# A change to a kernel

A Trainium2 kernel in raw Bass. Each change is traced through the code before it is run; then its result is given, and at the end why.

## The inputs

From the reference program:

~~~python
D_MODEL = 1024
BATCH = 1
SEQ = 512
DEPTH = 2
N_MIXERS = 4
HEAD_DIM = 64
ROPE_THETA = 10000.0
NORM_EPS = 1e-6
PLE_DIM = 256
Q_BLOCK = 128
NEG_INF = -1e30
DIFF_HEADS = D_MODEL // (2 * HEAD_DIM)
DIFF_VDIM = 2 * HEAD_DIM
DIFF_IN = 4 * DIFF_HEADS * HEAD_DIM + DIFF_HEADS * DIFF_VDIM
DIFF_OUT = DIFF_HEADS * DIFF_VDIM
DIFF_LAMBDA_STD = 0.1
NSA_HEADS = D_MODEL // HEAD_DIM
NSA_GROUPS = 4
NSA_CMP_LEN = 32
NSA_CMP_STRIDE = 16
NSA_CMP_HIDDEN = 128
NSA_SLC_BLOCK = 64
NSA_TOPN = 16
NSA_N_LOCAL = 2
NSA_WINDOW = 512
NSA_Q_CHUNK = 16
NSA_FORCE_BONUS = 1e4
NSA_IN = NSA_HEADS * HEAD_DIM + 6 * NSA_GROUPS * HEAD_DIM + 3 * NSA_HEADS
NSA_OUT = NSA_HEADS * HEAD_DIM
MOBA_HEADS = D_MODEL // HEAD_DIM
MOBA_BLOCK = 256
MOBA_TOPK = 3
MOBA_Q_CHUNK = 8
MOBA_IN = 3 * MOBA_HEADS * HEAD_DIM
MOBA_OUT = MOBA_HEADS * HEAD_DIM
DIL_PATTERNS = ((128, 1), (512, 4), (2048, 16))
DIL_HEADS = 8
DIL_Q_BLOCK = 64
DIL_IN = len(DIL_PATTERNS) * 3 * DIL_HEADS * HEAD_DIM
~~~

The reference program's inputs, by name, type and shape:

~~~text
x: float32 [1, 512, 1024]
p: float32 [2, 1, 512, 256]
positions: int32 [1, 512]
norm_gains: float32 [2, 4, 1024]
ple_norm_g: float32 [2, 1024]
ple_gate_w: float32 [2, 1024, 1024]
ple_proj_w: float32 [2, 256, 1024]
ffn_w_up: float32 [2, 1024, 5632]
ffn_conv_w: float32 [2, 3, 5632]
ffn_conv_b: float32 [2, 5632]
ffn_w_down: float32 [2, 2816, 1024]
diff_w_in: float32 [1, 1024, 3072]
diff_w_out: float32 [1, 1024, 1024]
diff_lam_q1: float32 [1, 64]
diff_lam_k1: float32 [1, 64]
diff_lam_q2: float32 [1, 64]
diff_lam_k2: float32 [1, 64]
diff_subln_g: float32 [1, 128]
nsa_w_in: float32 [1, 1024, 2608]
nsa_w_out: float32 [1, 1024, 1024]
nsa_ck_pos: float32 [1, 32, 64]
nsa_ck_w1: float32 [1, 32, 64, 128]
nsa_ck_w2: float32 [1, 128, 64]
nsa_cv_pos: float32 [1, 32, 64]
nsa_cv_w1: float32 [1, 32, 64, 128]
nsa_cv_w2: float32 [1, 128, 64]
moba_w_in: float32 [0, 1024, 3072]
moba_w_out: float32 [0, 1024, 1024]
dil_w_in: float32 [0, 1024, 4608]
dil_w_out: float32 [0, 512, 1024]
~~~

## The kernel

This version passes the check below. Parts that the changes do not touch are left out, as marked.

~~~python
from contextlib import ExitStack, contextmanager
import math
import numpy as np
import concourse.bass as bass
import concourse.mybir as mybir
F32 = mybir.dt.float32
F32R = mybir.dt.float32r
BF16 = mybir.dt.bfloat16
I32 = mybir.dt.int32
ALU = mybir.AluOpType
ACT = mybir.ActivationFunctionType
AX = mybir.AxisListType
P = 128
SEQ = 512
D = 1024
TT = SEQ // P
KT = D // P
HEAD = 64
# ... lines 19 to 27 left out
GROUPS = 4
GHEADS = D // HEAD // GROUPS
# ... lines 30 to 41 left out
for _name, _n in (("v", 8), ("qk", 2 * DIFF_HEADS), ("out0", 8), ("up0", 2 * FT), ("down0", FT),
                  ("gate0a", 4), ("ple0", 2), ("gate0b", 4),
                  ("cmp", GROUPS), ("branch", 1), ("group", 4 * GROUPS), ("out1", 8), ("up1", 2 * FT),
# ... lines 45 to 57 left out
class Chain:
    def __init__(self, engine, sem):
        self.engine, self.sem, self.base, self.n = engine, sem, 0, 0
    def step(self, ins):
        ins.then_inc(self.sem, 1)
        self.n += 1
    def link(self, ins):
        self.step(ins)
        self.engine.wait_ge(self.sem, self.base + self.n)
    def wait(self, last):
        self.engine.wait_ge(self.sem, self.base + self.n - last)
    @contextmanager
    def loop(self, start, end, per):
        before = self.base + self.n
        with self.engine.Fori(start, end) as i:
            self.base, self.n = before + per * (i - start), 0
            yield i
            assert self.n == per, (self.n, per)
        self.base, self.n = before + per * (end - start), 0
def trunk(nc, x_in, w_in, const_in, gain_in, conv_in, subln_in, lam_in, pos_in, pT_in, w1_in,
          cpos_in, w2_in, out):
    ctx = ExitStack()
    with ctx:
# ... lines 81 to 114 left out
        cst = sb("cst", [P, 3, TT * GHEADS])
# ... lines 116 to 132 left out
        keep1 = [("oT1_hi", [P, KT, SEQ], F32R), ("oT1_lo", [P, KT, SEQ], F32R),
                 ("kcmp", [P, GROUPS, N_PAD], F32), ("kc_hi", [P, GROUPS, N_PAD], F32R),
                 ("kc_lo", [P, GROUPS, N_PAD], F32R), ("Vblk", [P, GROUPS, GHEADS * HEAD], F32),
                 ("gates", [P, TT, 3 * D // HEAD], F32)]
        (oT1_hi, oT1_lo, kcmp, kc_hi, kc_lo, Vblk, gates, w1k, w1v, KR, VR, hid_k, hid_v, w2, cbias, gT, ksh, kt1, kt2) = overlay(
            *keep1, ("w1k", [P, CMP_LEN // 2, CMP_HIDDEN], F32), ("w1v", [P, CMP_LEN // 2, CMP_HIDDEN], F32),
            ("KR", [P, GROUPS + 1, SEQ], F32), ("VR", [P, GROUPS + 1, SEQ], F32),
            ("hid_k", [P, GROUPS, N_PAD], F32), ("hid_v", [P, GROUPS, N_PAD], F32),
            ("w2", [P, 2, HEAD], F32), ("cbias", [P, 2], F32), ("gT", [P, SEQ], F32),
            ("ksh", [HEAD, SEQ], F32), ("kt1", [HEAD, SEQ], F32), ("kt2", [HEAD, SEQ], F32))
        (_, _, _, _, _, _, _, cm, Vg, vT, Kh, Kl, Q0, Q1, Q2, Q3, gp, gpT, sc, pc, pcT, oc,
         og) = overlay(
            *[("again_" + n, s, d) for n, s, d in keep1],
            ("cm", [P, 2, TT * N_PAD], F32),
            ("Vg", [P, TT, P + HEAD], F32), ("vT", [P, SEQ], F32),
            ("Kh", [P, 2, SEQ], F32R), ("Kl", [P, 2, SEQ], F32R),
            ("Q0", [P, SEQ], F32R), ("Q1", [P, SEQ], F32R), ("Q2", [P, SEQ], F32R), ("Q3", [P, SEQ], F32R),
            ("gp", [P, 2, 2, SEQ], F32), ("gpT", [P, 2, 2, SEQ], F32),
            ("sc", [P, TT, GHEADS, N_PAD], F32), ("pc", [P, TT, GHEADS, N_PAD], F32),
            ("pcT", [P, TT, P], F32), ("oc", [P, TT, GHEADS, HEAD], F32),
            ("og", [P, TT, P], F32))
        Q = [Q0, Q1, Q2, Q3]
        gsh, gt1 = xn[:, 0:SEQ], xn[:, SEQ:2 * SEQ]
        rot = [y0[:, 2, :], y0[:, 3, :], vT[:, :]]
        opair = y0
        banks_a = ctx.enter_context(nc.psum_tensor("banks_a", [P, 4, 512], F32))
        banks_b = ctx.enter_context(nc.psum_tensor("banks_b", [P, 4, 512], F32))
        A, B = [banks_a[:, n, :] for n in range(4)], [banks_b[:, n, :] for n in range(4)]
        names = """
        x_in0 x_in1 x_in2 x_in3 consts_in gain_in gpost_in conv_in lamv_in pos_in sub_in
        w_in0 w_in1 w_hi_done w_lo_done units_done tile_done
        consts_ready ang_ready rope_in rope_tab lam_sum lam_exp lam_ready start_done
        std_done xn_done xT_done nhi_done nlo_done x_updated
        y0_done ystd_done v_done
        rope_done scores_done negmax_done probs_done mix_done mixT_done ovar_done orinv_done pT_done pv_done
        oraw_done onrm_done oT_done oThi_done oTlo_done
# ... lines 169 to 175 stand in the diff
        out_done chain_act chain_dve chain_pool
        """.split()
        S = {n: ctx.enter_context(nc.semaphore(n)) for n in names}
        block = ctx.enter_context(nc.Block())
        def tok(t):
            return slice(t * P, (t + 1) * P)
        def side(m):
            return slice(m * HEAD, (m + 1) * HEAD)
        def xT_banks(q, t):
            return ((A[0], A[1]), (A[2], A[3]), (B[0], B[1]), (B[2], B[3]))[t] if q == 0 else (B[0], B[1])
        def normed(q, t):
            return xn0[:, t, :] if q == 0 else xn[:, :]
        @block.sync
        def _(sp):
            for t in range(TT):
                sp.dma_start(x[:, t, :], x_in[:, t, :]).then_inc(S[f"x_in{t}"], 16)
                if t < RAW:
                    sp.dma_start(w_raw[t][:, :], w_in[t, :, :]).then_inc(S[f"w_in{t}"], 16)
            with sp.Fori(1, UNITS // RAW) as i:
                for r in range(RAW):
# ... lines 196 to 206 left out
        def _(pool):
            chain = Chain(pool, S["chain_pool"])
            link = chain.link
            for n, c in enumerate((-0.5, 1.5)):
                link(pool.memset(coef[:, n, :], c))
            def low(k, slot, u1):
                pool.wait_ge(S["w_hi_done"], u1)
                pool.tensor_tensor(w_lo[slot][:, :], w_raw[k % RAW][:, :], w_hi[slot][:, :].bitcast(F32),
                                   ALU.subtract).then_inc(S["w_lo_done"], 1)
# ... lines 216 to 222 left out
            def o_rinv(h):
                pool.wait_ge(S["ovar_done"], h + 1)
                v, e, y = osum[:, 0, :], osum[:, 1, :], osum[:, 2, :]
                link(pool.tensor_tensor(v, v, coef[:, 0, :], ALU.mult))
                for n in range(NEWTON):
                    link(pool.tensor_tensor(e, y, y, ALU.mult))
                    link(pool.tensor_tensor(e, e, v, ALU.mult))
                    link(pool.tensor_tensor(e, e, coef[:, 1, :], ALU.add))
                    last = pool.tensor_tensor(y, y, e, ALU.mult)
# ... lines 232 to 236 left out
            with chain.loop(0, (DIFF_HEADS - 2) // 2, 2 * 4 * NEWTON) as i:
# ... lines 238 to 246 left out
        def _(act):
            chain = Chain(act, S["chain_act"])
            link = chain.link
            def signal(ins, name, value):
                ins.then_inc(S[name], 1)
                act.wait_ge(S[name], value)
            def w_high(u, i=0, per=0):
# ... lines 254 to 258 left out
                act.activation(w_hi[u % RING][:, :], w_raw[u % RAW][:, :], ACT.Copy).then_inc(S["w_hi_done"], 1)
# ... lines 260 to 267 left out
            def nT_high(q, t):
                for b, bank in enumerate(xT_banks(q, t)):
                    act.wait_ge(S["xT_done"], 8 * q + 2 * t + b + 1)
                    signal(act.activation(nT_hi[:, 4 * b:4 * b + 4, tok(t)],
                                          bank.rearrange("p (k n) -> p k n", k=4), ACT.Copy),
# ... lines 273 to 311 left out
            def mlp(layer, name):
                U = PLAN[name]
                def pair(i, p, peeled):
# ... lines 315 to 331 left out
                    signal(act.activation(hT_hi[:, bass.ds(j, 1), :].rearrange("p a n -> p (a n)"),
                                          y0[:, 2 + p, :], ACT.Copy), "hhi_done", FT * layer + j + 1)
                for p in range(2):
                    pair(0, p, True)
                with chain.loop(1, FT // 2, 0) as i:
                    for p in range(2):
                        pair(i, p, False)
            def embed(layer, q, phase):
# ... lines 340 to 343 left out
                signal(act.activation(pe_hi[:, :, :], pe_raw[:, :, :], ACT.Copy), "pehi_done", layer + 1)
# ... lines 345 to 421 left out
            def p_turned(h, qt):
# ... lines 423 to 426 left out
                signal(act.activation(pT[:, qt % 2, 0:n], A[2][:, 0:n], ACT.Copy), "pT_done", 4 * h + qt + 1)
            def o_out(h):
# ... lines 429 to 432 left out
                signal(act.activation(o_raw[:, :, :], A[3].rearrange("p (t n) -> p t n", t=TT), ACT.Copy),
# ... lines 434 to 438 left out
            def head(h, p, first=False, last=False, i=0, per=0, u=0):
# ... lines 440 to 442 left out
                if not first:
# ... lines 444 to 451 left out
                if not first:
# ... lines 453 to 460 left out
            head(0, 0, first=True, u=UH + 2)
            with chain.loop(0, (DIFF_HEADS - 2) // 2, 2) as i:
# ... lines 463 to 476 left out
            for dst, src in ((w1k[:, :, :], w1_in[0, :, :, :]), (w1v[:, :, :], w1_in[1, :, :, :]), (w2[:, :, :], w2_in),
                             (KR[:, GROUPS, 0:CMP_LEN], cpos_in[0, :, :]), (VR[:, GROUPS, 0:CMP_LEN], cpos_in[1, :, :])):
                act.dma_start(dst, src).then_inc(S["cmpw_in"], 16)
            gains(4, None)
            for g in range(GROUPS):
                w_high(PLAN["cmp"] + RING + g)
                act.activation(VR[0:HEAD, g, :], A[g][HEAD:P, :], ACT.Copy).then_inc(S["shifted_done"], 1)
                act.activation(VR[HEAD:P, g, 0:SEQ - 1], A[g][HEAD:P, 1:SEQ], ACT.Copy).then_inc(S["shifted_done"], 1)
                act.wait_ge(S["kr_done"], g + 1)
                act.activation(KR[HEAD:P, g, 0:SEQ - 1], KR[0:HEAD, g, 1:SEQ], ACT.Copy)\
                    .then_inc(S["shifted_done"], 1)
            w_high(PLAN["cmp"] + RING + GROUPS)
# ... lines 489 to 492 left out
            for kv, dst in enumerate((hid_k, hid_v)):
                link(act.activation(cbias[:, kv:kv + 1], A[kv][:, GROUPS * N_CMP:GROUPS * N_CMP + 1], ACT.Copy))
                signal(act.activation(dst[:, :, 0:N_CMP], A[kv][:, 0:GROUPS * N_CMP].rearrange("p (g n) -> p g n", g=GROUPS),
                                      ACT.Gelu_apprx_tanh, bias=cbias[:, kv:kv + 1]), "gelc_done", kv + 1)
            act.wait_ge(S["gatesT_done"], 1)
            link(act.activation(gates[:, :, :], A[3].rearrange("p (t n) -> p t n", t=TT)[:, :, 0:3 * D // HEAD],
                                ACT.Copy))
            act.wait_ge(S["kv_done"], 2)
            for m in range(2):
                chain.step(act.activation(kcmp[side(m), :, :], A[2][0:HEAD, 0:P].rearrange("p (g n) -> p g n", g=GROUPS),
                                          ACT.Copy))
            chain.wait(0)
            signal(act.activation(kc_hi[:, :, :], kcmp[:, :, :], ACT.Copy), "kchi_done", 1)
            for h in range(GHEADS):
                signal(act.activation(Vblk[32 * h:32 * h + 32, :, HEAD * h:HEAD * h + HEAD],
                                      A[2][0:N_PAD, P:P + GROUPS * HEAD].rearrange("p (g n) -> p g n", g=GROUPS),
                                      ACT.Copy), "kvc_done", h + 1)
            act.dma_start(cm[:, 0, :], const_in[:, C_CMP:C_ALL]).then_inc(S["cm_in"], 16)
            def goT_high(pair, m):
                act.wait_ge(S["goT_done"], pair + 1)
                signal(act.activation(oT1_hi[:, bass.ds(pair, 1), :].rearrange("p a n -> p (a n)"),
                                      A[2 + m], ACT.Copy), "goThi_done", pair + 1)
            def group(g, first, i=0, u=0, per=0):
                def step(h, k):
                    return 16 * g + 4 * h + k
                def gexps(h, k):
                    qt = ORDER[k]
                    n = (qt + 1) * P
                    for c in range(2):
                        act.wait_ge(S["gnegmax_done"], step(h, k) + 1)
                        if not (first and h == 0 and k < 2):
                            act.wait_ge(S["gT_done"], 2 * step(h, k) - 2)
                        signal(act.activation(gp[:, k % 2, c, 0:n], B[2 * (k % 2) + c][:, 0:n], ACT.Exp,
                                              bias=nm[:, qt, c:c + 1],
                                              accum_out=sums[:, h % 2, qt, c:c + 1]),
                               "gprobs_done", 2 * step(h, k) + c + 1)
                def gp_turned(h, k):
                    n = (ORDER[k] + 1) * P
                    act.wait_ge(S["gT_done"], 2 * step(h, k) + 1)
                    if not (first and h == 0 and k < 2):
                        act.wait_ge(S["gpv_done"], step(h, k) - 1)
                    signal(act.activation(gpT[:, k % 2, 0, 0:n], A[2][:, 0:n], ACT.Copy), "gpTa_done",
                           step(h, k) + 1)
                def query_high(n):
                    act.wait_ge(S["groupkv_done"], 3 * g + 1 + n)
                    for m in range(2):
                        signal(act.activation(Q[2 * n + m][side(m), :], rot[n][side(m), :], ACT.Copy), "ghi_done",
                               8 * g + 2 * n + m + 1)
                w_high(u, i, per)
                if not first:
                    for m in range(2):
                        goT_high(2 * g - 2 + m, m)
                query_high(0)
                w_high(u + 1, i, per)
# ... lines 547 to 563 stand in the diff
                       "cpTc_done", g + 1)
                act.wait_ge(S["vTt_done"], g + 1)
                v3 = A[0].rearrange("p (t n) -> p t n", t=TT)
                link(act.activation(Vg[:, :, 0:P], v3, ACT.Copy))
                signal(act.activation(Vg[:, :, P:P + HEAD], v3[:, :, 0:HEAD], ACT.Copy), "vg_done", g + 1)
                gexps(*seq[1])
                for n, (h, k) in enumerate(seq):
                    gp_turned(h, k)
                    if n + 2 < len(seq):
                        gexps(*seq[n + 2])
                    if n == 1:
                        w_high(u + 3, i, per)
            UG = PLAN["group"] + RING
            group(0, True, u=UG)
            with chain.loop(1, GROUPS, 1) as g:
                group(g, False, i=g, u=UG, per=4)
            w_high(PLAN["out1"] + RING)
            for m in range(2):
                goT_high(2 * GROUPS - 2 + m, m)
            output_norm(2, 3, "out1", 8, 4, asked=1)
            gains(5, 3)
            mlp(1, "up1")
            output_norm(3, 4, "down1", FT, 5)
            embed(1, None, 5)
        @block.vector
        def _(dve):
            chain = Chain(dve, S["chain_dve"])
            link = chain.link
            def signal(ins, name, value):
                ins.then_inc(S[name], 1)
                dve.wait_ge(S[name], value)
            def prepare(q, t):
# ... lines 596 to 601 left out
                signal(dve.scalar_tensor_tensor(normed(q, t), x[:, t, :], rinv[:, t:t + 1], g_pre[:, :], ALU.mult,
                                                ALU.mult), "xn_done", 4 * q + t + 1)
            def nT_low(q, t):
                for b, bank in enumerate(xT_banks(q, t)):
                    dve.wait_ge(S["nhi_done"], 8 * q + 2 * t + b + 1)
                    signal(dve.tensor_tensor(nT_lo[:, 4 * b:4 * b + 4, tok(t)],
                                             bank.rearrange("p (k n) -> p k n", k=4),
                                             nT_hi[:, 4 * b:4 * b + 4, tok(t)].bitcast(F32), ALU.subtract),
                           "nlo_done", 8 * q + 2 * t + b + 1)
            def output_norm(r, phase, name, n, q):
# ... lines 612 to 616 left out
                def update(t):
# ... lines 618 to 620 left out
                    for y, cols in halves:
                        chain.step(dve.scalar_tensor_tensor(y, y, yst[:, 2, t:t + 1], g_post[:, cols], ALU.mult,
                                                            ALU.mult))
                    chain.wait(1)
                    chain.step(dve.tensor_tensor(x[:, t, 0:HALF], x[:, t, 0:HALF], y0[:, t, :], ALU.add))
                    chain.wait(1)
                    dve.tensor_tensor(x[:, t, HALF:D], x[:, t, HALF:D], A[t], ALU.add).then_inc(S["x_updated"], 1)
                    chain.wait(0)
# ... lines 629 to 636 left out
            def rope(bank, dst, name, value, rows=slice(0, P), tmp=None, scale=1.0):
                s_, a_, b_ = tmp
                chain.step(dve.tensor_tensor(a_, bank[rows, :], cosT[rows, :], ALU.mult))
                link(dve.stream_shuffle(s_, bank[rows, :], [(n + 16) % 32 for n in range(32)]))
                link(dve.scalar_tensor_tensor(b_, s_, scale, sinT[rows, :], ALU.mult, ALU.mult))
                signal(dve.scalar_tensor_tensor(dst, a_, scale, b_, ALU.mult, ALU.add), name, value)
            def mlp(layer, name):
                def pair(i, p):
                    j = 2 * i + p
                    def taps(v, dst, bank):
                        f = j + v * FT
                        dve.wait_ge(S["aff_done"], 2 * FT * layer + 2 * j + v + 1)
                        link(dve.scalar_tensor_tensor(dst[:, 1:SEQ], bank[:, 0:SEQ - 1], conv[:, bass.ds(4 * f + 1, 1)],
                                                      dst[:, 1:SEQ], ALU.mult, ALU.add))
                        last = dve.scalar_tensor_tensor(dst[:, 2:SEQ], bank[:, 0:SEQ - 2], conv[:, bass.ds(4 * f, 1)],
                                                        dst[:, 2:SEQ], ALU.mult, ALU.add)
# ... lines 653 to 656 left out
                    signal(dve.tensor_tensor(y0[:, 2 + p, :], y0[:, 2 + p, :], y0[:, p, :], ALU.mult), "h_done",
                           FT * layer + j + 1)
                    dve.wait_ge(S["hhi_done"], FT * layer + j + 1)
                    signal(dve.tensor_tensor(hT_lo[:, bass.ds(j, 1), :].rearrange("p a n -> p (a n)"), y0[:, 2 + p, :],
                                             hT_hi[:, bass.ds(j, 1), :].rearrange("p a n -> p (a n)").bitcast(F32),
                                             ALU.subtract), "hlo_done", FT * layer + j + 1)
                dve.wait_ge(S["conv_in"], 16 * (layer + 1))
                with chain.loop(0, FT // 2, 4) as i:
                    for p in range(2):
                        pair(i, p)
            def embed(layer, q, phase):
                Up = PLAN[f"ple{layer}"]
                dve.wait_ge(S["pehi_done"], layer + 1)
                signal(dve.tensor_tensor(pe_lo[:, :, :], pe_raw[:, :, :], pe_hi[:, :, :].bitcast(F32), ALU.subtract),
                       "pelo_done", layer + 1)
                dve.wait_ge(S["units_done"], Up + 1)
                for t in range(TT):
                    dve.wait_ge(S["sig_done"], 8 * layer + t + 1)
                    link(dve.tensor_tensor(sg[:, t, :], sg[:, t, :], B[t][:, :], ALU.mult))
                    signal(dve.tensor_tensor(x[:, t, 0:HALF], x[:, t, 0:HALF], sg[:, t, :], ALU.add), "xhalf_done",
                           4 * layer + t + 1)
                dve.wait_ge(S["units_done"], Up + 2)
                def second(t):
                    dve.wait_ge(S["sig_done"], 8 * layer + 4 + t + 1)
                    link(dve.tensor_tensor(sg[:, t, :], sg[:, t, :], A[t][:, :], ALU.mult))
                    signal(dve.tensor_tensor(x[:, t, HALF:D], x[:, t, HALF:D], sg[:, t, :], ALU.add), "x_updated",
# ... lines 683 to 707 left out
            link(dve.tensor_scalar(ang[:, :], ang[:, :], const[:, C_INV:C_INV + 1], None, ALU.mult))
            for n, (r, shift) in enumerate(((red, 0.0), (turn, 0.25))):
                k = cosT
                link(dve.tensor_scalar(k[:, :], ang[:, :], 1.0 / TWO_PI, shift, ALU.mult, ALU.add))
                link(dve.tensor_scalar(k[:, :], k[:, :], ROUND, None, ALU.add))
                link(dve.tensor_scalar(k[:, :], k[:, :], ROUND, None, ALU.subtract))
                link(dve.scalar_tensor_tensor(r[:, :], k[:, :], -PI_1, ang[:, :], ALU.mult, ALU.add))
                link(dve.scalar_tensor_tensor(r[:, :], k[:, :], -PI_2, r[:, :], ALU.mult, ALU.add))
                link(dve.scalar_tensor_tensor(r[:, :], k[:, :], -PI_3, r[:, :], ALU.mult, ALU.add))
                link(dve.tensor_scalar(r[:, :], r[:, :], shift * TWO_PI, None, ALU.add))
# ... lines 718 to 720 left out
            for n in range(2):
                link(dve.tensor_tensor(lam_p[:, n, :], lam_v[:, 2 * n, :], lam_v[:, 2 * n + 1, :], ALU.mult))
            signal(dve.tensor_reduce(lam[:, 0:2], lam_p[:, :, :], AX.X, ALU.add), "lam_sum", 1)
            dve.wait_ge(S["lam_exp"], 1)
            link(dve.tensor_tensor(neg_lam[:, :], lam[:, 3:4], lam[:, 2:3], ALU.subtract))
            link(dve.tensor_scalar(neg_lam[:, :], neg_lam[:, :], -LAMBDA_INIT, None, ALU.add))
            signal(dve.tensor_scalar(subg[:, :], subg[:, :], 1.0 - LAMBDA_INIT, None, ALU.mult), "lam_ready", 1)
# ... lines 728 to 733 left out
            def maxima(qt, b, scores, negmax, step):
                n = (qt + 1) * P
                dve.wait_ge(S[scores], 2 * step + 2)
                signal(dve.tensor_reduce(nm[:, qt, :], banks_b[:, b:b + 2, 0:n], AX.X, ALU.max, negate=True), negmax,
                       step + 1)
            def mix(h, p, qt):
# ... lines 740 to 743 left out
                link(dve.scalar_tensor_tensor(st1[:, 2:3], sums[:, p, qt, 0:1], neg_lam[:, :], st1[:, 1:2],
                                              ALU.mult, ALU.mult))
                if not (isinstance(h, int) and h == 0 and qt < 2):
                    dve.wait_ge(S["mixT_done"], 4 * h + qt - 1)
                signal(dve.scalar_tensor_tensor(amix[:, qt % 2, 0:n], pr[:, qt % 2, 1, 0:n], st1[:, 2:3],
                                                pr[:, qt % 2, 0, 0:n], ALU.mult, ALU.add),
                       "mix_done", 4 * h + qt + 1)
            def o_variance(h, p):
                dve.wait_ge(S["oraw_done"], h + 1)
                chain.step(dve.tensor_reduce(osum[:, 0, :], o_sq[:, :, :], AX.X, ALU.add))
                link(dve.tensor_scalar(osum[:, 1, :], sums[:, p, :, 0], 1e-30, None, ALU.max))
                link(dve.scalar_tensor_tensor(osum[:, 1, :], osum[:, 1, :], EPS, osum[:, 1, :], ALU.mult, ALU.mult))
                link(dve.scalar_tensor_tensor(osum[:, 0, :], osum[:, 0, :], 1.0 / P, osum[:, 1, :], ALU.mult,
                                              ALU.add))
                y = osum[:, 2, :].bitcast(I32)
                link(dve.tensor_scalar(y, osum[:, 0, :].bitcast(I32), 1, None, ALU.arith_shift_right))
                signal(dve.tensor_scalar(y, y, -1.0, float(0x5F3759DF), ALU.mult, ALU.add), "ovar_done", h + 1)
            def o_normed(h):
                dve.wait_ge(S["orinv_done"], h + 1)
                signal(dve.tensor_tensor(o_nrm[:, :, :], o_raw[:, :, :],
                                         osum[:, 2, :].unsqueeze(2).broadcast_to([P, TT, P]), ALU.mult),
                       "onrm_done", h + 1)
            def oT_low(h):
                dve.wait_ge(S["oThi_done"], h + 1)
                signal(dve.scalar_tensor_tensor(
                    oT0_lo[:, bass.ds(h, 1), :].rearrange("p a n -> p (a n)"), A[2][:, :], subg[:, :],
                    oT0_hi[:, bass.ds(h, 1), :].rearrange("p a n -> p (a n)").bitcast(F32), ALU.mult, ALU.subtract),
# ... lines 771 to 775 left out
            def head(h, p, first=False, last=False):
# ... lines 777 to 781 left out
                if not first:
# ... lines 783 to 785 left out
                if not first:
# ... lines 787 to 790 left out
                if not first:
# ... lines 792 to 795 left out
            head_rope(0, 0, 1)
            head(0, 0, first=True)
            with chain.loop(0, (DIFF_HEADS - 2) // 2, 2 * (12 + 6 + 5)) as i:
                for p in range(2):
                    head(2 * i + (p + 1), (p + 1) % 2)
            head(DIFF_HEADS - 1, 1, last=True)
            o_variance(DIFF_HEADS - 1, 1)
            o_normed(DIFF_HEADS - 1)
            oT_low(DIFF_HEADS - 1)
            output_norm(0, 0, "out0", 8, 1)
            mlp(0, "up0")
            output_norm(1, 1, "down0", FT, 2)
            embed(0, 3, 2)
            for g in range(GROUPS):
                dve.wait_ge(S["units_done"], PLAN["cmp"] + g + 1)
                rope(A[g], KR[0:HEAD, g, :], "kr_done", g + 1, rows=slice(0, HEAD),
                     tmp=(ksh[:, :], kt1[:, :], kt2[:, :]))
                if g == 0:
                    for pad in (hid_k[:, :, N_CMP:N_PAD], hid_v[:, :, N_CMP:N_PAD], KR[:, GROUPS, CMP_LEN:SEQ],
                                VR[:, GROUPS, CMP_LEN:SEQ]):
# ... lines 816 to 824 stand in the diff
                dve.wait_ge(S["goThi_done"], pair + 1)
                signal(dve.tensor_tensor(
                    oT1_lo[:, bass.ds(pair, 1), :].rearrange("p a n -> p (a n)"), A[2 + m],
                    oT1_hi[:, bass.ds(pair, 1), :].rearrange("p a n -> p (a n)").bitcast(F32), ALU.subtract),
                    "goTlo_done", pair + 1)
            def group(g, first):
                def step(h, k):
                    return 16 * g + 4 * h + k
                U = PLAN["group"]
                tmp = (gsh, gt1, gsh)
                flat = "p t h n -> p (t h) n"
                seq = [(h, k) for h in range(GHEADS) for k in range(TT)]
                def over_heads(mask):
                    return mask.rearrange("p (t n) -> p t n", t=TT)
                def gmaxima(h, k):
                    maxima(ORDER[k], 2 * (k % 2), "gscores_done", "gnegmax_done", step(h, k))
                def gp_turned(h, k):
# ... lines 842 to 858 stand in the diff
                                             oc[:, :, h, :], ALU.add), "opair_done", 4 * g + h + 1)
                for n in range(3):
                    dve.wait_ge(S["units_done"], U + 4 * g + (n + 1))
                    rope(B[n], rot[n], "groupkv_done", 3 * g + n + 1, tmp=tmp, scale=(SCALE, SCALE, 1.0)[n])
# ... lines 863 to 880 stand in the diff
                    chain.step(dve.tensor_tensor(sc[:, :, h, :], s4[:, :, h, :], over_heads(cm[:, 1, :]), ALU.add))
                chain.wait(0)
                link(dve.tensor_reduce(cst[:, 0, :], sc[:, :, :, :].rearrange(flat), AX.X, ALU.max))
                signal(dve.tensor_tensor(sc[:, :, :, :].rearrange(flat), sc[:, :, :, :].rearrange(flat),
                                         cst[:, 0, :].unsqueeze(2).broadcast_to([P, TT * GHEADS, N_PAD]), ALU.subtract),
                       "cexp_in", g + 1)
                gmaxima(*seq[0])
                dve.wait_ge(S["cexp_done"], g + 1)
                for h in range(GHEADS):
                    chain.step(dve.tensor_tensor(pc[:, :, h, :], pc[:, :, h, :], over_heads(cm[:, 0, :]), ALU.mult))
                chain.wait(0)
                signal(dve.tensor_reduce(cst[:, 1, :], pc[:, :, :, :].rearrange(flat), AX.X, ALU.add), "cp_done",
                       g + 1)
                link(dve.tensor_scalar(cst[:, 1, :], cst[:, 1, :], 1e-30, None, ALU.max))
                link(dve.reciprocal(cst[:, 2, :], cst[:, 1, :]))
                for t in range(TT):
                    ts_ = slice(t * GHEADS, (t + 1) * GHEADS)
                    chain.step(dve.tensor_tensor(
                        cst[:, 2, ts_], cst[:, 2, ts_],
                        gates[:, t, bass.ds(12 * g, 12)].rearrange("p (h b) -> p h b", b=3)[:, :, 0], ALU.mult))
                chain.wait(0)
                gmaxima(*seq[1])
                def blocks_out(m):
                    dve.wait_ge(S["coc_done"], 2 * g + m + 1)
                    src = A[1 - m].rearrange("p (th n) -> p th n", n=HEAD)
                    dst = oc[:, 2 * m:2 * m + 2, :, :].rearrange("p t h n -> p (t h) n")
                    signal(dve.tensor_tensor(
                        dst, src, cst[:, 2, 8 * m:8 * m + 8].unsqueeze(2).broadcast_to([P, 8, HEAD]), ALU.mult),
                        "oc_done", 2 * g + m + 1)
                blocks_out(0)
                for n, (h, k) in enumerate(seq):
                    gp_turned(h, k)
                    if n + 2 < len(seq):
# ... lines 914 to 922 stand in the diff
            for m in range(2):
                goT_low(2 * GROUPS - 2 + m, m)
            output_norm(2, 3, "out1", 8, 4)
            mlp(1, "up1")
            output_norm(3, 4, "down1", FT, 5)
            embed(1, None, 5)
        @block.tensor
        def _(pe):
            def weights(u):
                pe.wait_ge(S["w_lo_done"], u)
            def transpose(dst, src):
                return pe.matmul(dst, src, ident[:, :], start=True, stop=True, is_transpose=True)
            def transposes(q, t):
                pe.wait_ge(S["xn_done"], 4 * q + t + 1)
                if q and t:
                    pe.wait_ge(S["nlo_done"], 8 * q + 2 * t)
                for b, bank in enumerate(xT_banks(q, t)):
                    for k in range(4):
                        m = transpose(bank[:, k * P:(k + 1) * P], normed(q, t)[:, (4 * b + k) * P:(4 * b + k + 1) * P])
                    m.then_inc(S["xT_done"], 1)
            def features(bank, slot, rhs_hi, rhs_lo, part=None, cols=slice(0, SEQ)):
                steps = [(k, pas) for k in range(KT) for pas in range(3)]
# ... lines 945 to 1101 left out
            def head(h, p, first=False, last=False):
# ... lines 1103 to 1119 left out
                if not first:
# ... lines 1121 to 1123 left out
                if not first:
# ... lines 1125 to 1132 left out
            head(0, 0, first=True)
# ... lines 1134 to 1150 left out
            pe.wait_ge(S["kr_done"], GROUPS)
            pe.wait_ge(S["shifted_done"], 3 * GROUPS)
            pe.wait_ge(S["cmpw_in"], 80)
            pe.wait_ge(S["pad_ready"], 1)
            for kv, (w1, Z) in enumerate(((w1k, KR), (w1v, VR))):
                tokens_ = Z[:, :, :].rearrange("p g (n l) -> p g n l", l=CMP_STRIDE)
                for m in range(CMP_LEN // 2):
                    l = 2 * m
                    ins = pe.matmul(A[kv][:, 0:(GROUPS + 1) * N_CMP], w1[:, m, :],
                                    tokens_[:, :, l // CMP_STRIDE:l // CMP_STRIDE + N_CMP, l % CMP_STRIDE],
                                    start=m == 0, stop=m == CMP_LEN // 2 - 1)
                ins.then_inc(S["hid_done"], 1)
            pe.wait_ge(S["gsig_done"], 1)
            for t in range(TT):
                m = transpose(A[3][:, tok(t)], gT[:, tok(t)])
            m.then_inc(S["gatesT_done"], 1)
            def compressed_kv():
                pe.wait_ge(S["gelc_done"], 2)
                pe.matmul(A[2][0:HEAD, 0:P], w2[:, 0, :], hid_k[:, :, :].rearrange("p g n -> p (g n)"), start=True,
                          stop=True).then_inc(S["kv_done"], 1)
                for g in range(GROUPS):
                    m = pe.matmul(A[2][0:N_PAD, P + HEAD * g:P + HEAD * g + HEAD], hid_v[:, g, :], w2[:, 1, :],
                                  start=True, stop=True)
                m.then_inc(S["kv_done"], 1)
            def gturn_o(m):
                for t in range(TT):
                    mm = transpose(A[2 + m][:, tok(t)], opair[:, m, tok(t)])
                mm.then_inc(S["goT_done"], 1)
            def group(g, first):
# ... lines 1180 to 1186 stand in the diff
                    else:
                        pe.wait_ge(S["oread_done"], 8 * g)
                    for t in range(TT):
                        for h in range(GHEADS):
                            to = A[1][:, (t * GHEADS + h) * N_PAD:(t * GHEADS + h + 1) * N_PAD]
                            for kc in (kc_hi, kc_lo):
                                m = pe.matmul(to, Q[h][:, tok(t)],
                                              kc[:, bass.ds(g, 1), :].rearrange("p a n -> p (a n)"),
                                              start=kc is kc_hi, stop=kc is kc_lo)
                    m.then_inc(S["csc_done"], 1)
                def cturn():
                    pe.wait_ge(S["cp_done"], g + 1)
                    if not first:
                        pe.wait_ge(S["goTlo_done"], 2 * g)
                    for t in range(TT):
                        m = transpose(A[3][:, tok(t)], pc[:, t, :, :].rearrange("p h n -> p (h n)"))
                    m.then_inc(S["cpT_done"], 1)
                def vturn():
                    pe.wait_ge(S["vT_done"], g + 1)
                    for t in range(TT):
                        m = transpose(A[0][:, tok(t)], vT[:, tok(t)])
                    m.then_inc(S["vTt_done"], 1)
                def cvalues(m):
                    if m == 0:
                        pe.wait_ge(S["cpTc_done"], g + 1)
                    else:
                        pe.wait_ge(S["vg_done"], g + 1)
                    for t in range(2):
                        mm = pe.matmul(A[1 - m][:, 256 * t:256 * t + 256], pcT[:, 2 * m + t, :],
                                       Vblk[:, bass.ds(g, 1), :].rearrange("p a n -> p (a n)"), start=True, stop=True)
                    mm.then_inc(S["coc_done"], 1)
                def gscores(h, k):
                    qt = ORDER[k]
# ... lines 1220 to 1226 stand in the diff
                        for rows, K in ((slice(0, P), Kh), (side(h % 2), Kl)):
                            pe.matmul(B[2 * (k % 2) + c][:, 0:n], Q[h][rows, tok(qt)], K[rows, c, 0:n],
                                      start=K is Kh, stop=False)
                    for c in range(2):
                        pe.matmul(B[2 * (k % 2) + c][:, n - P:n], ident_b[:, :], causal_b[:, :], start=False,
                                  stop=True).then_inc(S["gscores_done"], 1)
                def gturn(h, k):
                    pe.wait_ge(S["gprobs_done"], 2 * step(h, k) + 2)
                    if not (first and h == 0 and k == 0):
                        pe.wait_ge(S["gpTa_done"], step(h, k))
                        pe.wait_ge(S["gpTv_done"], step(h, k))
                    for c in range(2):
                        for kb in range(ORDER[k] + 1):
                            m = transpose(A[2 + c][:, kb * P:(kb + 1) * P], gp[:, k % 2, c, kb * P:(kb + 1) * P])
                        m.then_inc(S["gT_done"], 1)
                def gvalues(h, k):
                    qt = ORDER[k]
                    pe.wait_ge(S["gpTa_done"], step(h, k) + 1)
                    pe.wait_ge(S["gpTv_done"], step(h, k) + 1)
                    if (h, k) == (0, 0):
                        pe.wait_ge(S["oc_done"], 2 * g + 2)
                    elif k == 0:
                        pe.wait_ge(S["oread_done"], 8 * g + 2 * h)
                    for c in range(2):
                        for kb in range(qt + 1):
                            m = pe.matmul(A[c][:, tok(qt)], gpT[:, k % 2, c, kb * P:(kb + 1) * P],
                                          Vg[:, kb, HEAD * c:HEAD * c + P], start=kb == 0, stop=kb == qt)
                    m.then_inc(S["gpv_done"], 1)
                U = PLAN["group"]
                seq = [(h, k) for h in range(GHEADS) for k in range(TT)]
                for n in range(4):
                    weights(4 * g + (U + n + 1))
                    features(B[n], (U + n) % RING, nT_hi, nT_lo).then_inc(S["units_done"], 1)
                    if n == 0 and first:
                        compressed_kv()
                    if n == 0 and not first:
                        pe.wait_ge(S["opair_done"], 4 * g)
                        for m in range(2):
# ... lines 1265 to 1272 stand in the diff
                for n, (h, k) in enumerate(seq):
                    gturn(h, k)
                    if n + 2 < len(seq):
                        gscores(*seq[n + 2])
                    if n:
                        gvalues(*seq[n - 1])
                    else:
                        cvalues(1)
                gvalues(*seq[-1])
            group(0, True)
            with pe.Fori(1, GROUPS) as g:
                group(g, False)
            def last_pairs(n):
                if n == 1:
                    pe.wait_ge(S["opair_done"], 4 * GROUPS)
                    for m in range(2):
                        gturn_o(m)
                if n == 3:
                    pe.wait_ge(S["goTlo_done"], 2 * GROUPS)
            output(PLAN["out1"], 8, 4, oT1_hi, oT1_lo, KT, 2, last_pairs)
# ... lines 1293 to 1304 left out
def pack(i):
# ... lines 1306 to 1311 left out
    kv = GROUPS * HEAD
# ... lines 1313 to 1317 left out
    for layer in range(LAYERS):
        if layer == 1:
            units += [by_features(pair("kc", "vc", g)) for g in range(GROUPS)]
# ... lines 1321 to 1324 left out
            for g in range(GROUPS):
# ... lines 1326 to 1379 left out
~~~

## The check

Each version is built for the chip and then run in the instruction-level simulator with its race detector on. The run must end, and the outputs must be finite and agree with the reference within bounds. A version can fail by a data race, a semaphore race, a deadlock, NaN or inf, wrong values, a read of memory that it has not written, or a refusal by the build. The simulator fills memory that was never written with NaN and refuses most reads of bytes that still belong to an earlier tile.

## Change 1, to the kernel above

~~~diff
--- before.py
+++ after.py
@@ -169,7 +169,7 @@
         aff_done gateconv_done conv_done gelu_done h_done hhi_done hlo_done
         ple_in pehi_done pelo_done sig_done xhalf_done
         cmpw_in kr_done shifted_done gsig_done gatesT_done hid_done gelc_done kv_done kvc_done kchi_done kclo_done pad_ready cm_in
-        groupkv_done ghi_done glo_done vT_done vTt_done vg_done
+        groupkv_done ghi_done glo_done gkx_done vT_done vTt_done vg_done
         csc_done cexp_in cexp_done cp_done cpT_done cpTc_done coc_done oc_done
         gscores_done gnegmax_done gprobs_done gT_done gpTa_done gpTv_done gpv_done
         oread_done opair_done goT_done goThi_done goTlo_done
@@ -547,17 +547,20 @@
                 query_high(1)
                 w_high(u + 2, i, per)
                 act.wait_ge(S["groupkv_done"], 3 * g + 3)
-                for c in range(2):
-                    for own in (True, False):
+                for own in (True, False):
+                    for c in range(2):
                         m = c if own else 1 - c
                         signal(act.activation(Kh[side(m), c, :], rot[2][side(c), :], ACT.Copy), "ghi_done",
-                               8 * g + 4 + 2 * c + (not own) + 1)
+                               8 * g + 4 + 2 * (not own) + c + 1)
+                act.wait_ge(S["glo_done"], 6 * g + 6)
+                for c in range(2):
+                    signal(act.activation(Kl[side(1 - c), c, :], Kl[side(c), c, :].bitcast(F32), ACT.Copy), "gkx_done",
+                           2 * g + c + 1)
                 act.wait_ge(S["cexp_in"], g + 1)
                 signal(act.activation(pc[:, :, :, :], sc[:, :, :, :], ACT.Exp), "cexp_done", g + 1)
                 seq = [(h, k) for h in range(GHEADS) for k in range(TT)]
                 gexps(*seq[0])
                 act.wait_ge(S["units_done"], PLAN["group"] + 4 * g + 4)
-                act.wait_ge(S["glo_done"], 8 * g + 8)
                 signal(act.activation(vT[:, :], B[3], ACT.Copy), "vT_done", g + 1)
                 act.wait_ge(S["cpT_done"], g + 1)
                 signal(act.activation(pcT[:, :, :], A[3].rearrange("p (t n) -> p t n", t=TT), ACT.Copy),
@@ -816,9 +819,6 @@
                         chain.step(dve.memset(pad, 0.0))
                     chain.wait(0)
                     signal(dve.memset(Vblk[:, :, :], 0.0), "pad_ready", 1)
-            dve.wait_ge(S["kchi_done"], 1)
-            dve.tensor_tensor(kc_lo[:, :, :], kcmp[:, :, :], kc_hi[:, :, :].bitcast(F32), ALU.subtract)\
-                .then_inc(S["kclo_done"], 1)
             dve.wait_ge(S["cm_in"], 16)
             link(dve.tensor_scalar(cm[:, 1, :], cm[:, 0, :], -MASKED, MASKED, ALU.mult, ALU.add))
             def goT_low(pair, m):
@@ -842,17 +842,19 @@
                     n = (ORDER[k] + 1) * P
                     dve.wait_ge(S["gT_done"], 2 * step(h, k) + 2)
                     signal(dve.tensor_copy(gpT[:, k % 2, 1, 0:n], A[3][:, 0:n]), "gpTv_done", step(h, k) + 1)
-                def post(h):
+                def weights_of_branches(h):
                     link(dve.tensor_scalar(st2[:, 0, :, :], sums[:, h % 2, :, :], 1e-30, None, ALU.max))
                     link(dve.reciprocal(st2[:, 1, :, :], st2[:, 0, :, :]))
                     link(dve.tensor_tensor(st2[:, 0, :, :], st2[:, 1, :, :], gates[:, :, bass.ds(12 * g + (3 * h + 1), 2)],
                                            ALU.mult))
+                def read_branches(h):
                     dve.wait_ge(S["gpv_done"], step(h, TT - 1) + 1)
                     og4 = og[:, :, :].rearrange("p t (b n) -> p b t n", b=2)
                     for c in range(2):
                         ins = dve.tensor_tensor(og4[:, c, :, :], A[c].rearrange("p (t n) -> p t n", t=TT)[:, :, 0:HEAD],
                                                 st2[:, 0, :, c].unsqueeze(2).broadcast_to([P, TT, HEAD]), ALU.mult)
                         signal(ins, "oread_done", 8 * g + 2 * h + c + 1)
+                def add_branches(h):
                     link(dve.tensor_tensor(og[:, :, 0:HEAD], og[:, :, 0:HEAD], og[:, :, HEAD:P], ALU.add))
                     dst = opair[:, h // 2, :].rearrange("p (t n) -> p t n", t=TT)
                     signal(dve.tensor_tensor(dst[:, :, HEAD * (h % 2):HEAD * (h % 2) + HEAD], og[:, :, 0:HEAD],
@@ -863,18 +865,20 @@
                     if n == 0 and not first:
                         for m in range(2):
                             goT_low(2 * g - 2 + m, m)
+                    if n == 2 and first:
+                        dve.wait_ge(S["kchi_done"], 1)
+                        dve.tensor_tensor(kc_lo[:, :, :], kcmp[:, :, :], kc_hi[:, :, :].bitcast(F32), ALU.subtract)\
+                            .then_inc(S["kclo_done"], 1)
                     if n < 2:
                         for m in range(2):
                             dve.wait_ge(S["ghi_done"], 8 * g + 2 * n + m + 1)
                             signal(dve.tensor_tensor(Q[2 * n + m][side(1 - m), :], rot[n][side(m), :],
                                                      Q[2 * n + m][side(m), :].bitcast(F32), ALU.subtract), "glo_done",
-                                   8 * g + 2 * n + m + 1)
+                                   6 * g + 2 * n + m + 1)
                 for c in range(2):
-                    for own in (True, False):
-                        m = c if own else 1 - c
-                        dve.wait_ge(S["ghi_done"], 8 * g + 4 + 2 * c + 1)
-                        dve.tensor_tensor(Kl[side(m), c, :], rot[2][side(c), :], Kh[side(c), c, :].bitcast(F32),
-                                          ALU.subtract).then_inc(S["glo_done"], 1)
+                    dve.wait_ge(S["ghi_done"], 8 * g + 4 + c + 1)
+                    dve.tensor_tensor(Kl[side(c), c, :], rot[2][side(c), :], Kh[side(c), c, :].bitcast(F32),
+                                      ALU.subtract).then_inc(S["glo_done"], 1)
                 dve.wait_ge(S["csc_done"], g + 1)
                 s4 = A[1].rearrange("p (t h n) -> p t h n", t=TT, h=GHEADS)
                 for h in range(GHEADS):
@@ -914,9 +918,14 @@
                         gmaxima(*seq[n + 2])
                     if n == 0:
                         blocks_out(1)
+                    if k == TT - 1:
+                        weights_of_branches(h)
                     if h and k == 0:
-                        post(h - 1)
-                post(GHEADS - 1)
+                        read_branches(h - 1)
+                    if h and k == 1:
+                        add_branches(h - 1)
+                read_branches(GHEADS - 1)
+                add_branches(GHEADS - 1)
             group(0, True)
             with chain.loop(1, GROUPS, 3 * 3 + 4 + 1 + 4 + 2 + TT + 4 * 4) as g:
                 group(g, False)
@@ -1180,7 +1189,7 @@
                 def step(h, k):
                     return 16 * g + 4 * h + k
                 def compressed_scores():
-                    pe.wait_ge(S["glo_done"], 8 * g + 4)
+                    pe.wait_ge(S["glo_done"], 6 * g + 4)
                     if first:
                         pe.wait_ge(S["kvc_done"], GHEADS)
                         pe.wait_ge(S["kclo_done"], 1)
@@ -1220,7 +1229,7 @@
                     n = (qt + 1) * P
                     if (h, k) == (0, 0):
                         pe.wait_ge(S["ghi_done"], 8 * g + 8)
-                        pe.wait_ge(S["glo_done"], 8 * g + 8)
+                        pe.wait_ge(S["gkx_done"], 2 * g + 2)
                     elif (h, k) != (0, 1):
                         pe.wait_ge(S["gprobs_done"], 2 * step(h, k) - 2)
                     for c in range(2):
@@ -1265,8 +1274,8 @@
                             gturn_o(m)
                     if n == 2:
                         compressed_scores()
-                        gscores(*seq[0])
                 cturn()
+                gscores(*seq[0])
                 vturn()
                 gscores(*seq[1])
                 cvalues(0)
~~~

### Trace

1. The hunks in order.
 - Names: adds semaphore `gkx_done`.
 - ACT `group`: the four `Kh` copies run own halves first, then crossed halves. A wait on `glo_done` 6g+6 follows, then two new `Kl` half copies raising `gkx_done`. The `glo_done` wait of 8g+8 before the `vT` write goes.
 - DVE before the groups: the `kc_lo` subtraction and its `kchi_done` wait leave.
 - DVE `post` is split into `weights_of_branches`, `read_branches` and `add_branches` (`st2`, `og`, `opair`, banks A[0] and A[1]).
 - DVE `group`: `kc_lo` returns at n == 2 of the first group; `glo_done` counts six per group; two `Kl` subtractions instead of four.
 - DVE end of `group`: places the three parts of `post` at k == 3, 0 and 1.
 - PE: `compressed_scores` waits 6g+4; `gscores` at (0, 0) waits `gkx_done` 2g+2; `gscores(*seq[0])` moves from n == 2 to after `cturn()`.

2. Do the `ghi_done` values match the new copy order? ACT raises it four times for Q (8g+1 to 8g+4). The K copies wait for `8 * g + 4 + 2 * (not own) + c + 1`. For g = 0 that gives own 5, 6 and crossed 7, 8; for g = 3 it gives 29, 30, 31, 32. DVE waits `8 * g + 4 + c + 1`, which is 5 and 6, exactly after `Kh[side(c), c, :]` is written for c = 0 and 1. The counts agree.

3. Does `glo_done` add up? DVE signals the Q lows at 6g+1 to 6g+4, then two unwaited increments give 6g+5 and 6g+6. In group 1 the first Q low signals 7. PE's 6g+4 covers the Q lows and ACT's 6g+6 covers both `Kl` halves. All increments come from DVE, and the next group's exact wait follows them on the same queue. This closes.

4. Are the new `Kl` copies legal and ordered? `act.activation(Kl[side(1 - c), c, :], Kl[side(c), c, :].bitcast(F32), ACT.Copy)` reads SBUF and writes SBUF from one 64-partition half to the other, as the `VR` and `KR` copies on ACT do; nothing from PSUM is involved. The source bytes are written by DVE under `glo_done`, and ACT waits 6g+6 first. PE waits `gkx_done` 2g+2 before using `Kl`: for g = 0 that is 2, for g = 3 it is 8, the total of two per group. The reader `side(h % 2)` with c either equals the own half or the crossed half, and both are covered.
 For the write in group g+1 against PE reads in group g: ACT has waited through `gexps`, whose `gnegmax_done` follows `gscores_done` of the last step. This closes.

5. Is the removed wait before the `vT` write needed? `rot[2]` is `vT`, and DVE's `Kl` subtractions read it. ACT has already waited `glo_done` 6g+6 before reaching `act.activation(vT[:, :], B[3], ACT.Copy)`. The earlier wait covers the later write.

6. Is `kc_lo` written before PE reads it? At g = 0, n == 2, after the third `rope`, DVE waits `kchi_done` 1 and raises `kclo_done`. PE waits `kclo_done` 1 in `compressed_scores` after its features n = 2. `kchi_done` needs `kv_done` 2, raised in `compressed_kv` at n = 0, so no cycle forms there. With `kchi_done` gone, DVE's next wait before the groups is `cm_in` 16, which ACT issues after `kv_done`, `kchi_done` and the four `kvc_done` values. It therefore still orders the `cm[:, 1, :]` write after those.

7. Does the chain count of the DVE loop hold? The loop constant ends in `4 * 4`. `post` had three links before the branch reads and one after. `weights_of_branches` has three and `add_branches` one, so four heads give 16. The `kc_lo` step uses no chain and runs only in the first group. The assertion holds.

8. Is `st2` overwritten while still needed? For h = 0, weights come at n = 3, reads at n = 4 and the add at n = 5. Weights of h = 1 come at n = 7. For h = 3, weights come at n = 15, then read and add after the loop. `sums[:, h % 2]` is complete at k == 3, since `gp_turned(h, 3)` waits on `gT_done`, which follows `gprobs_done`. PE's `gvalues(h, 0)` waits `oread_done` 8g+2h, and for h = 1 that is 2, raised by `read_branches(0)` at DVE n = 4. DVE reaches n = 4 through `gmaxima(*seq[5])` at n = 3, and the scores for seq[5] are issued by PE at its n = 3, before `gvalues(1, 0)` at n = 5. No cycle from this split.

9. Now the move on PE. After the n loop PE runs:
 `cturn()`
 `gscores(*seq[0])`
 `vturn()`
 `gscores(*seq[1])`
 `cturn` begins with `pe.wait_ge(S["cp_done"], g + 1)`. Question: can DVE raise `cp_done` before the scores of seq[0] exist?

10. DVE's unchanged lines after `cexp_in` read `gmaxima(*seq[0])`, then `dve.wait_ge(S["cexp_done"], g + 1)`, then the `pc` products, then the `tensor_reduce` that signals `cp_done`. `gmaxima(0, 0)` calls `maxima(ORDER[k], 2 * (k % 2), "gscores_done", "gnegmax_done", step(h, k))`, whose first act is `dve.wait_ge(S[scores], 2 * step + 2)`. At g = 0 step is 0, so the value is 2.

11. Who raises `gscores_done`? Only `gscores`, once per c with the causal matmul, so twice per step. Before the first call on PE the semaphore is 0. The first call is now behind `cturn`.
 Values at g = 0: PE waits `cp_done` ≥ 1, currently 0. DVE waits `gscores_done` ≥ 2, currently 0. DVE's raise of `cp_done` lies behind its wait on its own queue, and PE's raise of `gscores_done` lies behind PE's wait. The Trainium skill gives PE reordering only for LDWEIGHTS, with matmuls starting and completing in program order, and VectorE as strict FIFO, so neither queue gets past its wait.

12. Can another engine break it? ACT has finished `cexp_done` (its `cexp_in` wait is met, since DVE raises that before `gmaxima`). It then sits in `gexps(*seq[0])` on `gnegmax_done` ≥ 1, which DVE raises only after its maximum. ACT raises neither `cp_done` nor `gscores_done`. The printed parts of Pool only make weight lows and normalisation work. The cycle stands. In the version before, `gscores(*seq[0])` ran at n == 2, ahead of `cturn`, so DVE was served first.

13. Could something fail earlier? Up to this point the new accesses are those of steps 2 to 6, all ordered by waits, and the build counts of step 7 agree. The `Kl` copies on ACT finish without any dependency on the stuck pair. No earlier fault is found in the printed lines.

14. Weighing: one fault, certain on every schedule, in group 0. PE stops in `cturn` for `cp_done` 1 while DVE stops in `gmaxima(*seq[0])` for `gscores_done` 2, with ACT waiting behind DVE. The remaining parts of the change close. The forecast is a deadlock in the first group.

Verdict before the run: it deadlocks (chance of passing: 2 in 100).

### Result

The version deadlocked.

~~~text
DeadlockException: Deadlock detected!
simulate(): machine quiescent with 17 timeline(s) still parked — deadlock:
  Core 0: DVE waits for PE, PE waits for DVE.
  The program has branches, so an instruction said to be still to come may never run.
  Core 0: DVE is stuck at I-3869 (TensorReduce, kernel.py:740): gscores_done (Sem189) is 0 and must be >= 2. PE I-7607 (Matmult, kernel.py:1240) would add 1, but comes 9 instructions after I-7597, where PE is stuck; 63 more instructions would add to it.
  Core 0: PE is stuck at I-7597 (Matmult, ker
~~~

## Trying a fix

Steps 9 to 11 found it: DVE I-3869 is `maxima` holding `gscores_done` 0 against 2; PE I-7597, whose entry is cut, fits `cturn`, ahead of I-7607. The repair must issue `gscores(*seq[0])` before `cturn()`; directly before keeps it after the fourth `features`.

~~~diff
--- before.py
+++ after.py
@@ -1275,6 +1275,6 @@
                     if n == 2:
                         compressed_scores()
+                gscores(*seq[0])
                 cturn()
-                gscores(*seq[0])
                 vturn()
                 gscores(*seq[1])
~~~

`gscores(*seq[0])` waits only for `ghi_done` 8g+8 and `gkx_done` 2g+2, neither of which needs `cp_done`, so DVE passes its maximum and reaches `cp_done`. The scores fill B[0] and B[1], already read by the ropes; `vturn` still guards B[3]. No count or space changes. The split of `post` has not yet run, but its waits and sixteen links close on paper; a fault hidden there is the remaining risk. Chance of passing: 88 in 100.

The patched version passed the check.

The pass confirms that the cycle is gone and that `post`, in its three parts, runs through all groups; it proves no hunk alone, and the patched version was not run on a chip. The patch cures the fault by order and adds no wait. It gives up placing the first scores behind `cturn()`, but keeps them behind the fourth `features`. Another place is n == 2, after `compressed_scores()`, which would take back that move whole. The "must" of the try is too strong: moving DVE's `gmaxima(*seq[0])` to directly behind its `cp_done` signal would also open the cycle on paper and leave the first scores behind `cturn()`.

## Why change 1 failed

A wait may stand ahead of a producer on one queue only if the engine that answers the wait does not need that producer first. The rule comes from the code's waits plus the Trainium skill's in-order queues (VectorE strict FIFO, matmuls in program order). Before the change, the place of the first scores ahead of `cturn` protected these lines; no semaphore did. A chip would hang too.

The trace in hindsight. The forecast was right, and steps 9 to 11 decided it. Step 12 correctly put ACT out of the way: at `gnegmax_done` it depends on DVE. One comparison in step 4 is false: the `VR` copies on ACT read PSUM (`A[g]`), so only the `KR` copy goes from SBUF to SBUF across halves as the new `Kl` copies do; the step's conclusion does not need `VR`. The failing run stopped in the first group, so it says nothing of steps 4 to 8 beyond it; the patched version keeps the `Kl` copies, the split of `post` and the moved `kc_lo`, and its pass fits their closing. Step 12 spoke only of Pool's printed parts, and step 13 limited itself to printed lines; the message, naming only DVE and PE as waiting on each other, fits both.

To carry over. When a producer on one queue is moved behind a wait, find the engine that raises that wait's semaphore and check whether it waits for that producer, directly or through another engine, earlier on its own in-order queue.
